# A change to a kernel

A Trainium2 kernel in raw Bass. Each change is traced through the code before it is run; then its result is given, and at the end why.

## The inputs

From the reference program:

~~~python
D_MODEL = 1024
BATCH = 1
SEQ = 512
DEPTH = 1
CHUNK = 64
N_META = 16
Q_BLOCK = 128
EPS = 1e-6
GLA_HEADS = 4
GLA_DK = 64
GLA_DV = 128
GLA_GATE_RANK = 16
GLA_TAU = 16.0
GLA_QK = GLA_HEADS * GLA_DK
GLA_VW = GLA_HEADS * GLA_DV
MLA_HEADS = 4
MLA_Q_RANK = 256
MLA_KV_RANK = 128
MLA_NOPE = 128
MLA_ROPE = 64
MLA_V = 128
MLA_OUT = MLA_HEADS * MLA_V
ROPE_BASE = 10000.0
D_MIX = GLA_VW + MLA_OUT
IN_WIDTHS = (GLA_QK, GLA_QK, GLA_VW, GLA_VW, GLA_GATE_RANK, MLA_Q_RANK, MLA_KV_RANK, MLA_ROPE)
D_IN = sum(IN_WIDTHS)
N_GROUPS = 8
EXPERTS_PER_GROUP = 8
N_EXPERTS = N_GROUPS * EXPERTS_PER_GROUP
TOP_K = 2
D_EXPERT = 512
MOE_BLOCK = 128
HG_HEADS = 8
HG_DK = 64
HG_DV = 64
HG_WIDTH = HG_HEADS * HG_DK
CONV_WIDTH = 512
CONV_K = 3
N_BRANCH = 2
PEER_HEADS = 8
PEER_NKEYS = 128
PEER_N = PEER_NKEYS * PEER_NKEYS
PEER_QDIM = 256
PEER_HALF = PEER_QDIM // 2
PEER_TOPK = 16
PEER_BLOCK = 128
IN_SPLITS = [HG_WIDTH] * 4 + [CONV_WIDTH] * 3 + [N_BRANCH * D_MODEL]
def setup_inputs(seed=0):
    out = dict(first_inputs(seed))
    for name, value in second_inputs(seed + 1).items():
        if name != "x":
            out[name + "_2"] = value
    return out
def setup_inputs(seed=0):
    import zlib
    import numpy as np
    out = dict(_drawn_inputs(seed))
    spreads = {}
    factors = {'mla_q_norm': 4.65,
     'mla_kv_norm': 3.791,
     'router_group_b': 11.61,
     'router_expert_b': 12.656,
     'hg_lb_logits_2': 4.142,
     'hg_out_norm_g_2': 12.171,
     'norm_final_g_2': 23.859,
     'gla_b_a': 3.236,
     'gla_out_norm': 6.238,
     'ffn_norm': 3.574,
     'norm_ffn_g_2': 10.805}
    for name, (base, spread) in spreads.items():
        noise = np.random.default_rng([zlib.crc32(name.encode()), seed]).standard_normal(out[name].shape)
        drawn = base * np.exp(spread * noise) if base else spread * noise
        out[name] = __import__('jax').numpy.asarray(drawn.astype(out[name].dtype))
    for name, factor in factors.items():
        out[name] = (out[name] * factor).astype(out[name].dtype)
    return out
~~~

## The kernel

This version passes the check below. Parts that the changes do not touch are left out, as marked.

~~~python
import math
from contextlib import ExitStack
import numpy as np
import concourse.bass as bass
from concourse import mybir
F32 = mybir.dt.float32
U32 = mybir.dt.uint32
I32 = mybir.dt.int32
ACT = mybir.ActivationFunctionType
ALU = mybir.AluOpType
AX = mybir.AxisListType
P = 128
D = 1024
KD = D // P
# ... lines 15 to 17 left out
NT = SEQ // P
# ... lines 19 to 21 left out
HT = SEQ // 2
FIRST, SECOND = slice(META, META + HT), slice(META + HT, L)
# ... lines 24 to 37 left out
KH = HG_W // P
PEER_H, NKEYS, TOPK = 8, 128, 16
RING = 10
# ... lines 41 to 44 left out
    at = 0
# ... lines 46 to 54 left out
        self.engine, self.sem, self.n = engine, sem, 0
# ... lines 56 to 59 left out
class Core:
# ... lines 61 to 64 left out
    def sem(self, name):
        self.sems.append(self.nc.alloc_semaphore(name=name))
        return self.sems[-1]
    def lasting(self, name):
        return self.nc.alloc_semaphore(name="lasting_" + name)
# ... lines 70 to 73 left out
    def sb(self, name, shape, dt=F32):
        return self.stack.enter_context(self.nc.sbuf_tensor("sb_" + name, shape, dt))
# ... lines 76 to 85 left out
    def sb(self, name, shape, dt=F32):
        return self.stack.enter_context(self.core.nc.sbuf_tensor(f"{self.name}_{name}", shape, dt))
    def sem(self, name):
        return self.core.sem(f"{self.name}_{name}")
# ... lines 90 to 93 left out
        self.rows = core.sb("rows", [P, KD, 512])
# ... lines 95 to 111 left out
    core.ident = core.sb("ident", [P, P])
# ... lines 113 to 115 left out
FIRST_JOBS = ("T11", "T0", "T1", "T2", "T3", "V4", "V0", "V1", "V2", "V3", "MU", "T10", "T8", "T9", "T4", "T5",
# ... lines 117 to 121 left out
def first_mixer(core, A, y):
    nc, ps, vec, ident = core.nc, core.psum, core.vec, core.ident
    PAIRS, NC, HALF = 2, SEQ // CHUNK, L // 2
# ... lines 125 to 161 left out
        p_ps, mx, ex, pn, t_ps, t_out, pv_ps, pv_out = (
            st.sem(n) for n in ("psc", "mx", "ex", "pn", "tp", "to", "pvp", "pvo"))
        w_tile, w_ready, w_used, turns = core.w.tiles, core.w.ready, core.w.summed, core.w.turns
        core.w.turns += len(FIRST_TILES) // U
        at = {name: n for n, name in enumerate(FIRST_JOBS)}
# ... lines 167 to 576 left out
                        dve.scalar_tensor_tensor(out=xn[:, k, c], in0=h[:, k, c], scalar=vec[:, VEC["mix"]][:, k:k + 1],
                                                 in1=n_rs[:, c], op0=ALU.mult, op1=ALU.mult).then_inc(xn_ready, 1)
# ... lines 579 to 683 left out
                def normalize(n):
                    dve.wait_ge(ex, n + 1)
                    step(dve.reciprocal(stat[:, 3, n:n + 1], stat[:, 2, n:n + 1]))
                    c = keys_of(n)
                    dve.tensor_scalar(prob[:, n % 3, 0:c], prob[:, n % 3, 0:c], stat[:, 3, n:n + 1], None, ALU.mult).then_inc(pn, 1)
# ... lines 689 to 694 left out
def route(core, A, y, wr, landed, gathered, T_rows, gates, block_tok, spill):
    nc, ps, ident, h = core.nc, core.psum, core.ident, core.h
    NS = SPILL + 1
# ... lines 698 to 704 left out
        rows = core.w.rows[:].rearrange("p (i b) c -> p i (b c)", b=2)
# ... lines 706 to 717 left out
        ex = st.sb("ex", [P, NS + 1])
# ... lines 719 to 724 left out
        pick, both = room(0, [2, NT, N_EXPERTS]), room(512, [NT, N_EXPERTS])
# ... lines 726 to 954 left out
def experts(core, A, wr, landed, gathered, got, work, T_rows, Y_rows, block_tok, spill):
    nc, ps, ident = core.nc, core.psum, core.ident
    F, RING, PAIRS = D_EXPERT, MOE_RING, N_EXPERTS // 2
# ... lines 958 to 970 left out
        used = [st.sem(n) for n in ("gate", "up", "down")]
# ... lines 972 to 1015 left out
        def result_out(act, u, n, wait):
            act.wait_ge(used[DOWN], n + 1)
            act.wait_ge(stored[u], wait)
            for b in range(2):
                act.activation(yo[:, u, b * 512:(b + 1) * 512], ps[:, 6 + b], ACT.Copy).then_inc(yo_ready, 1)
# ... lines 1021 to 1143 left out
    nc, ps, ident, vec, h, xn = core.nc, core.psum, core.ident, core.vec, core.h, core.y
# ... lines 1145 to 1153 left out
        (weighed, mixed, t_ps, added, squared, gains_ready, summed, plain, inv4, root4) = (
            st.sem(n) for n in ("weighed", "mixed", "tps", "added", "sq", "gains", "sum", "plain", "inv4", "root4"))
# ... lines 1156 to 1205 left out
                def add(i):
                    dve.wait_ge(t_ps, i + 1)
                    dve.tensor_tensor(tile(h, i), tile(h, i), ps[:, 2 * i:2 * i + 2].rearrange("p b (k c) -> p (b k) c", c=P),
                                      ALU.add).then_inc(added, 1)
# ... lines 1210 to 1262 left out
    conv = [A["w_in2b"][part * KH + p] for p in range(KH) for part in (1, 2, 0)]
# ... lines 1264 to 1271 left out
def second_mixer(core, A, ya1, halo):
    nc, ps, vec, ident = core.nc, core.psum, core.vec, core.ident
    NC, NL = SEQ // CHUNK, len(LEVELS) + 1
    with core.stage("mix2") as st:
# ... lines 1276 to 1286 left out
        ga = st.sb("ga", [P, KD, SEQ])
        eb, kd = ga[:, 0:KH], ga[:, KH:KD]
        F = st.sb("F", [P, 2, KH, SEQ])
        Q, K = st.sb("Q", [P, 2, KH, SEQ]), st.sb("K", [P, 2, KH, SEQ])
# ... lines 1291 to 1309 left out
        FQG, GA, CONV, GB, BR, OUT = 0, 12, 20, 32, 40, 48
# ... lines 1311 to 1314 left out
        with nc.Block() as block:
# ... lines 1316 to 1330 left out
            def _(pe):
                def product(n):
                    pe.wait_ge(w_ready[n % U], 16 * (turns + n // U + 1))
                    turn = bank_turn(n)
# ... lines 1335 to 1355 left out
                def updates():
                    pe.wait_ge(kt_out, NT)
                    pe.wait_ge(copied, 2 * KH + NT)
                    for j in range(NC - 1):
                        i, r = j // 2, slice(CHUNK * (j % 2), CHUNK * (j % 2) + CHUNK)
                        for hd in range(HG_H):
                            c = slice(HG_D * hd, HG_D * hd + HG_D)
                            o = slice(HG_D * (hd % 2), HG_D * (hd % 2) + HG_D)
                            at = (j // 2 % 2) * 256 + (hd // 2) * HG_D
                            last = nc.tensor.matmul(ps[o, 2 * (j % 2) + j // 4, at:at + HG_D], kdt[r, i, c], v[r, i, c], start=True, stop=True)
                    last.then_inc(u_ps, 1)
                def level(n, tiles=range(NT)):
# ... lines 1368 to 1372 left out
                    for i in tiles:
# ... lines 1374 to 1377 left out
                        for hd in range(HG_H):
                            r = slice(64 * (hd % 2), 64 * (hd % 2) + 64)
                            kk = K[r, n % 2, hd // 2, c] if n < NL - 1 else k[r, hd // 2, c]
# ... lines 1381 to 1384 left out
                def outputs():
                    pe.wait_ge(s_out, 2 * NL * NT)
                    for p in range(KH):
                        for i in range(NT):
                            for half in range(2):
# ... lines 1390 to 1393 left out
                                for j in (2 * i, 2 * i + 1):
                                    last = nc.tensor.matmul(ps[r, p, j * CHUNK:(j + 1) * CHUNK], state[r, p, j],
                                                            qe[r, p, j * CHUNK:(j + 1) * CHUNK], start=False, stop=j % 2 == 1,
                                                            skip_group_check=True)
                        last.then_inc(o_ps, 1)
                def sums(p):
# ... lines 1400 to 1584 left out
            def _(dve):
# ... lines 1586 to 1646 left out
                for j in range(NC - 1):
                    at = (j // 2 % 2) * 256
# ... lines 1649 to 1697 left out
                dve.sem_inc(next_inv, 1)
# ... lines 1699 to 1701 left out
QUERIES = 2 * PEER_H
# ... lines 1703 to 1722 stand in the diff
    if name == "query":
        return A["w_query"][m % QUERIES]
# ... lines 1725 to 1729 left out
def peer(core, A, late, halo, out):
    nc, ps, ident, h = core.nc, core.psum, core.ident, core.h
    hn = core.y
# ... lines 1733 to 1741 stand in the diff
        q = st.sb("q", [P, 2, HT])
        near = st.sb("near", [P, H, 2, 2 * NKEYS])
# ... lines 1744 to 1748 left out
        square = st.sb("square", [P, 2, K * K])
        cand, cand2, hit = square[:, 0], square[:, 1], square[:].rearrange("p s (a b) -> p s a b", b=K)
# ... lines 1751 to 1762 stand in the diff
        hr = core.w.rows[:].rearrange("p (i b) c -> p i (b c)", b=2)
# ... lines 1764 to 1794 stand in the diff
                def result_out(i):
                    sp.wait_ge(done, i + 1)
# ... lines 1797 to 1812 stand in the diff
                    sp.dma_start(out[NT - 1][:, 512 * c:512 * (c + 1)], res[:, 512 * c:512 * (c + 1)]).then_inc(saved, 16)
                sp.wait_ge(saved, 16 * NT + 16)
            @block.gpsimd
            def _(pool):
                for n in range(NT * PICKS):
                    g, slot = n // K, n % RING
                    i, j = tile_of(g), head_of(g) * K + n % K
# ... lines 1820 to 1826 stand in the diff
            @block.tensor
            def _(pe):
# ... lines 1829 to 1832 left out
                def query(m):
# ... lines 1834 to 1837 left out
                    if m == QUERIES:
                        pe.wait_ge(hn_ready, 1)
                    for k in range(KD):
# ... lines 1841 to 1873 stand in the diff
                                         start=k % 4 == 0, stop=False, skip_group_check=True)
# ... lines 1875 to 1914 left out
                def late_sum():
                    pe.wait_ge(added, KD)
                    pe.wait_ge(late_sq, KD)
# ... lines 1918 to 1945 stand in the diff
                            late_sum()
                        elif name == "conv":
# ... lines 1948 to 1950 left out
                        elif m < OUT:
                            branches(m - BR)
# ... lines 1953 to 1971 stand in the diff
                    n = place_of["query", 2 * r + 1]
# ... lines 1973 to 1975 left out
                    act.activation(q[:].rearrange("p s c -> p (s c)"), ps[:, 4], ACT.Copy).then_inc(q_out, 1)
# ... lines 1977 to 1983 stand in the diff
                    act.wait_ge(w_used[n % U], turns + n // U + 1)
                    if x >= 3:
                        act.wait_ge(conv_done, x // 3)
                    act.activation(conv_c, ps[:, 6, 0:HT], ACT.Copy).then_inc(conv_copied, 1)
                def gate_out(m):
                    n = place_of["late", m]
                    act.wait_ge(w_used[n % U], turns + n // U + 1)
                    act.activation(ga[:, m] if m < KD else gb[:, m - KD], ps[:, 6 + m % 2, 0:HT], ACT.Copy).then_inc(gated, 1)
                def sigmoids(n):
                    act.wait_ge(gated, KD * (n + 1))
                    t, ready = ((ga, sig_a), (gb[:], sig_b))[n]
                    act.activation(t, t, ACT.Sigmoid).then_inc(ready, 1)
# ... lines 1996 to 2022 stand in the diff
                    if i >= 1:
                        act.wait_ge(saved, 16 * i)
                    act.activation(res.rearrange("p (b c) -> p b c", b=2),
                                   ps[:, BANK[i]:BANK[i] + 2], ACT.Square, accum_out=stat[:, i, 0:1]).then_inc(squared, 1)
                    act.wait_ge(meaned, i + 1)
                    act.activation(stat[:, i, 3:4], stat[:, i, 2:3], ACT.Sqrt).then_inc(rooted, 1)
                def last_gelu(x):
# ... lines 2030 to 2042 stand in the diff
                    act.wait_ge(saved, 16 * i)
                    for c in range(2):
                        act.wait_ge(half_sum, c + 1)
                        act.activation(res[:, 512 * c:512 * (c + 1)], ps[:, BANK[i] + c], ACT.Square,
                                       accum_out=tail[:, c:c + 1]).then_inc(half_squared, 1)
# ... lines 2048 to 2090 stand in the diff
                last_squares()
            @block.vector
            def _(dve):
                step = Chain(dve, own)
                dve.tensor_tensor(hn[:, :, 0:HT], hn[:, :, 0:HT], first_rs.unsqueeze(1).to_broadcast([P, KD, HT]), ALU.mult).then_inc(scaled, 1)
# ... lines 2096 to 2107 left out
                def experts_found(g):
# ... lines 2109 to 2113 left out
                    dve.sem_inc(e_in, 1)
                def picks_found(g):
                    i, h = tile_of(g), head_of(g)
                    step(dve.tensor_copy(idf[:], idx[:]))
                    step(dve.tensor_scalar(part[:, 0], pos[:], 4, None, ALU.logical_shift_right))
# ... lines 2119 to 2156 stand in the diff
                    dve.wait_ge(half_squared, 1)
# ... lines 2158 to 2164 left out
                    for c in range(2):
                        dve.scalar_tensor_tensor(out=res[:, 512 * c:512 * (c + 1)], in0=ps[:, BANK[i] + c],
                                                 scalar=stat[:, i, 3:4], in1=gain[:, 512 * c:512 * (c + 1)],
                                                 op0=ALU.mult, op1=ALU.mult).then_inc(done, 1)
# ... lines 2169 to 2177 stand in the diff
                    step(dve.tensor_scalar(stat[:, i, 1:2], stat[:, i, 0:1], 1.0 / D, EPS, ALU.mult, ALU.add))
                    step(dve.reciprocal(stat[:, i, 2:3], stat[:, i, 1:2]))
                    dve.sem_inc(meaned, 1)
                    dve.wait_ge(rooted, i + 1)
                    for c in range(2):
                        last = dve.scalar_tensor_tensor(out=res[:, 512 * c:512 * (c + 1)], in0=ps[:, BANK[i] + c],
                                                        scalar=stat[:, i, 3:4], in1=gain[:, 512 * c:512 * (c + 1)],
                                                        op0=ALU.mult, op1=ALU.mult)
                    step(last)
                    dve.sem_inc(done, 1)
                def convolved(p):
                    n, w = place_of["conv", 3 * p + 2], core.vec[:, VEC["conv"]]
                    dve.wait_ge(conv_copied, p + 1)
                    dve.wait_ge(w_used[n % U], turns + n // U + 1)
                    dve.tensor_copy(cc[:, 0:2], halo[:, p])
                    step(dve.tensor_tensor(cc[:, 2:], conv_c, ps[:, 7, 0:HT], ALU.mult))
                    step(dve.tensor_scalar(yb1[:, p], cc[:, 2:], w[:, 2 * KH + p:2 * KH + p + 1], None, ALU.mult))
                    for back in (1, 2):
                        tap = (2 - back) * KH + p
                        step(dve.scalar_tensor_tensor(out=yb1[:, p], in0=cc[:, 2 - back:2 - back + HT], scalar=w[:, tap:tap + 1], in1=yb1[:, p],
                                                      op0=ALU.mult, op1=ALU.add))
                    dve.tensor_tensor(yb1[:, p], yb1[:, p], ps[:, 7, HT:], ALU.mult).then_inc(conv_done, 1)
                def merge(m):
                    n = place_of["late", BR + m]
                    if m == 0:
                        dve.wait_ge(sig_a, 1)
                        dve.wait_ge(sig_b, 1)
                    dve.wait_ge(w_used[n % U], turns + n // U + 1)
                    dve.tensor_tensor(ga[:, m], ga[:, m], ps[:, 6 + m % 2, 0:HT], ALU.mult)
                    step(dve.tensor_tensor(gb[:, m], gb[:, m], ps[:, 6 + m % 2, HT:], ALU.mult))
                    dve.tensor_tensor(ga[:, m], ga[:, m], gb[:, m], ALU.add).then_inc(merged, 1)
                def add(m):
                    n = place_of["late", OUT + m]
                    dve.wait_ge(w_used[n % U], turns + n // U + 1)
                    dve.tensor_tensor(h[:, m, SECOND], h[:, m, SECOND], ps[:, 6 + m % 2, 0:HT], ALU.add).then_inc(added, 1)
                def normalize():
                    dve.wait_ge(late_ss, 1)
                    step(dve.tensor_scalar(mean, ps[:, 6, 0:HT], 1.0 / D, EPS, ALU.mult, ALU.add))
                    step(dve.reciprocal(mean, mean))
                    dve.sem_inc(late_inv, 1)
                def normalized():
# ... lines 2219 to 2223 left out
                    dve.sem_inc(hn_ready, 1)
                for g in range(2):
# ... lines 2226 to 2254 stand in the diff
        core = Core(nc, stack)
# ... lines 2256 to 2259 left out
        with core.stage("second") as st:
            late = st.sb("late", [P, 2, KH, HT])
# ... lines 2262 to 2272 left out
def constants():
# ... lines 2274 to 2293 left out
    c["reset_main"] = np.broadcast_to(starts[MAIN], (P, SEQ))
# ... lines 2295 to 2300 stand in the diff
    order = np.zeros(P, np.float32)
    for slot in range(P):
# ... lines 2303 to 2365 left out
~~~

## The check

Each version is built for the chip and then run in the instruction-level simulator with its race detector on. The run must end, and the outputs must be finite and agree with the reference within bounds. A version can fail by a data race, a semaphore race, a deadlock, NaN or inf, wrong values, a read of memory that it has not written, or a refusal by the build. The simulator fills memory that was never written with NaN and refuses most reads of bytes that still belong to an earlier tile.

## Change 1, to the kernel above

~~~diff
--- before.py
+++ after.py
@@ -1703,20 +1703,24 @@
 GA, GB, BR, OUT = (KD * n for n in range(4))
 LATE = 4 * KD
 JOBS_AT = {}
+FAN, PART = 4, 32
+BATCH = FAN
+BATCHES = NT * PEER_H * TOPK // BATCH
+PER = TOPK // BATCH
 def _jobs():
-    for g in range(10):
-        JOBS_AT.setdefault(8 * g, []).append(("query", 6 + g))
-        if g % 2:
-            JOBS_AT.setdefault(8 * g + 4, []).append(("scores", 3 + g // 2))
+    for r in range(3, PEER_H):
+        JOBS_AT.setdefault(PER * (r - 3), []).append(("query", 2 * r))
+        JOBS_AT.setdefault(PER * (r - 3) + 1, []).append(("query", 2 * r + 1))
+        JOBS_AT.setdefault(PER * (r - 3) + 2, []).append(("scores", r))
     for j in range(3 * KH + LATE):
-        JOBS_AT.setdefault(4 + 7 * j // 4, []).append(("conv", j) if j < 3 * KH else ("late", j - 3 * KH))
-    JOBS_AT.setdefault(82, []).append(("late_sum", 0))
+        JOBS_AT.setdefault(2 + 7 * j // 8, []).append(("conv", j) if j < 3 * KH else ("late", j - 3 * KH))
+    JOBS_AT.setdefault(41, []).append(("late_sum", 0))
     for h in range(PEER_H):
-        JOBS_AT.setdefault(92 + 16 * h, []).append(("query", QUERIES + 2 * h))
-        JOBS_AT.setdefault(96 + 16 * h, []).append(("query", QUERIES + 2 * h + 1))
-        JOBS_AT.setdefault(100 + 16 * h, []).append(("scores", PEER_H + h))
-    for b, job in ((90, ("rows", 2)), (94, ("rows", 3)), (98, ("residual", 2)), (128, ("residual", 3))):
-        JOBS_AT.setdefault(b, []).append(job)
+        JOBS_AT.setdefault(46 + PER * h, []).append(("query", QUERIES + 2 * h))
+        JOBS_AT.setdefault(47 + PER * h, []).append(("query", QUERIES + 2 * h + 1))
+        JOBS_AT.setdefault(48 + PER * h, []).append(("scores", PEER_H + h))
+    JOBS_AT.setdefault(52, []).append(("residual", 2))
+    JOBS_AT.setdefault(76, []).append(("residual", 3))
 _jobs()
 TILES_ORDER = [("query", m) for m in range(2, 6)] + [job for b in sorted(JOBS_AT) for job in JOBS_AT[b] if job[0] in ("query", "conv", "late")]
 def late_weights(A, name, m):
@@ -1733,9 +1737,9 @@
     xn = core.y[:, :, HT:]
     H, K = PEER_H, TOPK
     LOW = -3.0e38
-    PICKS, BATCH, GROUPS = H * K, 2, 2 * NT * PEER_H // 2
-    BATCHES, PER = NT * PICKS // BATCH, K // BATCH
-    DIAGS = 4
+    PICKS, GROUPS = H * K, NT * PEER_H
+    TILE = PICKS // BATCH
+    BLOCKS = 4
     with core.stage("peer") as st:
         ring = st.sb("ring", [P, RING, 2 * D])
         keys = st.sb("keys", [P, 2 * H, NKEYS])
@@ -1751,12 +1755,13 @@
         top, pos = st.sb("top", [P, K]), st.sb("pos", [P, K], U32)
         part, pf = st.sb("part", [P, 2, K], U32), st.sb("pf", [P, 2, K])
         found = st.sb("found", [P, 2, K])
-        which = st.sb("which", [P, K])
         ex, sums = st.sb("ex", [P, 2, K]), st.sb("sums", [P, GROUPS, 2])
+        own_pick = st.sb("own_pick", [P, 2, 2, K])
         pick = st.sb("pick", [P, NT, PICKS], U32)
         gate, dots = st.sb("gate", [P, NT, PICKS]), st.sb("dots", [P, NT, PICKS])
-        acts, mix = st.sb("acts", [P, DIAGS, BATCH]), st.sb("mix", [P, DIAGS, BATCH])
-        diag = st.sb("diag", [P, DIAGS, BATCH, P])
+        acts, mix = st.sb("acts", [P, BLOCKS, BATCH]), st.sb("mix", [P, BLOCKS, BATCH])
+        block_of = st.sb("block", [P, BLOCKS, BATCH, PART])
+        spread = st.sb("spread", [P, PART])
         stat = st.sb("stat", [P, NT, 4])
         cc, conv_c = gb[:, 0:2].rearrange("p k c -> p (k c)")[:, 0:2 + HT], gb[:, 2]
         conv_copied, conv_done = st.sem("convc"), st.sem("convd")
@@ -1764,31 +1769,39 @@
         gain = gb[:, 0:KD // 2].rearrange("p k c -> p (k c)")
         res = late[:, 0].rearrange("p k c -> p (k c)")
         ya1, yb1 = late[:, 0], late[:, 1]
-        ga = hr[:, 2:4].rearrange("p i (k c) -> p (i k) c", c=HT)
+        ga = h[:, :, FIRST]
         sqn = gb
         mean, rs = ya1[:, 0], ya1[:, 1]
         place_of = {job: n for n, job in enumerate(TILES_ORDER)}
         first_keys, first_q, first_rs, _ = first_search(core)
         scaled = st.sem("scaled")
-        BANK = (0, 2, 6, 0)
+        BANK = (0, 2, 0, 2)
+        ROW_BANKS = ((0, 1, 2, 3, 6, 7), (4,), (6, 7), (6, 7))
         (loaded, own, q_out, s_ps, s_out, r_ps, r_out, picked, e_in, e_out, dotted, gelued, mixed, diagonal, spent,
          squared, meaned, rooted, done, saved, gain_in, gated, sig_a, sig_b, merged, added, late_sq, late_ss, late_inv,
          late_root, hn_ready) = (
             st.sem(n) for n in ("ld", "own", "qo", "sp", "so", "rp", "ro", "pick", "ei", "eo", "dot", "gelu", "mix",
                                 "diag", "spent", "sq", "mean", "root", "done", "saved", "gain", "gated", "sga", "sgb", "merged", "added", "lsq", "lss", "linv",
             "lroot", "hn"))
+        which_ready, gate_ready, turned, taken = (st.sem(n) for n in ("which", "gatev", "turned", "taken"))
         landed = [st.sem(f"row{n}") for n in range(RING)]
         half_sum, half_squared = st.sem("hsum"), st.sem("hsq")
         tail = st.sb("tail", [P, 4])
         LAST = BATCHES - 1
+        SQUARES_AT = (47, 2 * TILE + 2, 3 * TILE + 2)
         w_ready, w_used, turns = core.w.ready, core.w.summed, core.w.turns
         def tile_of(g):
-            return 2 * (g // (2 * H)) + g % 2
+            return g // H
         def head_of(g):
-            return g % (2 * H) // 2
+            return g % H
         def place(b):
             g = b // PER
             return tile_of(g), head_of(g) * K + b % PER * BATCH
+        SCORED = [("scores", r) for r in range(3)]
+        for b in range(BATCHES):
+            SCORED += [job for job in JOBS_AT.get(b, ()) if job[0] == "scores"]
+        def turns_before(b):
+            return min(GROUPS, 2 + max(0, (b + PER - 3) // PER))
         with nc.Block() as block:
             @block.sync
             def _(sp):
@@ -1797,16 +1810,17 @@
                     sp.dma_start(out[i], res).then_inc(saved, 16)
                 sp.dma_start(keys[:], A["keys"]).then_inc(loaded, 16)
                 sp.dma_start(io[:], A["iota16"]).then_inc(loaded, 16)
+                sp.dma_start(spread[:], A["spread"]).then_inc(loaded, 16)
                 for n, (name, m) in enumerate(TILES_ORDER):
                     if n >= U:
                         if (name, m) == ("query", QUERIES):
                             sp.wait_ge(hn_ready, 1)
                             sp.dma_start(gain, A["final2_rows"]).then_inc(gain_in, 16)
-                        if (name, m) == ("query", QUERIES + 10):
+                        if (name, m) == ("query", QUERIES + 8):
                             result_out(0)
-                            result_out(1)
                         sp.wait_ge(w_used[n % U], turns + n // U)
                         sp.dma_start(core.w.tiles[:, n % U], late_weights(A, name, m)).then_inc(w_ready[n % U], 16)
+                result_out(1)
                 result_out(2)
                 for c in range(2):
                     sp.wait_ge(done, NT + c)
@@ -1820,7 +1834,7 @@
                     if n % K == 0:
                         pool.wait_ge(picked, g + 1)
                     if n >= RING:
-                        pool.wait_ge(spent, n - RING + 1)
+                        pool.wait_ge(spent, (n - RING) // BATCH + 1)
                     pool.indirect_dma_start(out=ring[:, slot], out_offset=None, in_=A["peer_uv"],
                                             in_offset=bass.IndirectOffsetOnAxis(ap=pick[:, i, j:j + 1], axis=0)
                                             ).then_inc(landed[slot], 16)
@@ -1841,33 +1855,59 @@
                         last = nc.tensor.matmul(ps[:, 4, side * HT:(side + 1) * HT], core.w.tiles[:, u, k],
                                                 hn[:, k, half * HT:(half + 1) * HT], start=k == 0, stop=k == KD - 1)
                     last.then_inc(w_used[u], 1)
-                def scores(r):
+                def scores(r, taken_before):
                     if r == 1:
-                        pe.wait_ge(loaded, 32)
+                        pe.wait_ge(loaded, 48)
                     if r >= 1:
                         pe.wait_ge(q_out, r)
                         pe.wait_ge(s_out, r)
+                    if taken_before:
+                        pe.wait_ge(picked, taken_before)
+                        pe.wait_ge(taken, taken_before)
                     for s in range(2):
                         for i in range(2):
                             qs, ks = (q[:, s], keys[:, 2 * (r % H) + s]) if r else (first_q[:, s], first_keys[:, s])
                             last = nc.tensor.matmul(ps[:, 5, (2 * s + i) * P:(2 * s + i + 1) * P], qs[:, i * P:(i + 1) * P],
                                                     ks, start=True, stop=True)
                     last.then_inc(s_ps, 1)
-                def rows(i, bank):
+                def turn(g, scored, parts=(0, 1)):
+                    if 0 in parts:
+                        pe.wait_ge(s_out, scored)
+                        if g >= 1:
+                            pe.wait_ge(picked, g)
+                            pe.wait_ge(taken, g)
+                        pe.wait_ge(which_ready, g + 1)
+                    if 1 in parts:
+                        pe.wait_ge(gate_ready, g + 1)
+                    if parts == (1,):
+                        pe.wait_ge(picked, 1)
+                    n0, n1 = parts[0], parts[-1] + 1
+                    for a in range(FAN):
+                        for kk in range(FAN):
+                            o = ps[PART * kk:PART * kk + PART, 5, 0:2 * K].rearrange("p (s c a) -> p s c a", s=2, a=FAN)
+                            src = own_pick[:, g % 2].rearrange("p s (c k) -> p s c k", k=FAN)
+                            last = nc.tensor.matmul(o[:, n0:n1, :, a], ident[:, PART * a:PART * a + PART], src[:, n0:n1, :, kk],
+                                                    start=True, stop=True)
+                    last.then_inc(turned, len(parts))
+                def rows(i, step):
+                    banks = ROW_BANKS[i]
+                    if i >= 2 and step == 0:
+                        pe.wait_ge(hn_ready, 1)
+                        pe.wait_ge(late_inv, 1)
+                    if step >= len(banks):
+                        pe.wait_ge(r_out, 8 * i + step - len(banks) + 1)
+                    a, c = step // 2, step % 2
+                    bank = banks[step % len(banks)]
+                    for k in range(4 * c, 4 * c + 4):
+                        src = hn[:, k, i * P + PART * a:i * P + PART * (a + 1)]
+                        for kk in range(FAN):
+                            last = nc.tensor.matmul(ps[PART * kk:PART * (kk + 1), bank, (k % 4) * P:(k % 4 + 1) * P], src, ident[:],
+                                                    start=True, stop=True)
+                    last.then_inc(r_ps, 1)
+                def residual(i):
                     if i >= 2:
                         pe.wait_ge(hn_ready, 1)
-                        pe.wait_ge(late_inv, 1)
-                    if i == 3:
-                        pe.wait_ge(r_out, 6)
-                    for k in range(KD):
-                        last = nc.tensor.transpose(ps[:, bank + k // 4, (k % 4) * P:(k % 4 + 1) * P],
-                                                   hn[:, k, i * P:(i + 1) * P], ident[:])
-                    last.then_inc(r_ps, 1)
-                def residual(i):
-                    if i == 2:
-                        pe.wait_ge(r_out, 8)
-                    if i == 3:
-                        pe.wait_ge(done, 1)
+                        pe.wait_ge(done, i - 1)
                     for k in range(KD):
                         nc.tensor.matmul(ps[:, BANK[i] + k // 4, (k % 4) * P:(k % 4 + 1) * P],
                                          h[:, k, META + i * P:META + (i + 1) * P], ident[:],
@@ -1918,28 +1958,62 @@
                     for m in range(KD):
                         last = nc.tensor.matmul(ps[:, 6, 0:HT], core.ones[:], sqn[:, m], start=m == 0, stop=m == KD - 1)
                     last.then_inc(late_ss, 1)
-                scores(0)
+                def mixing(b):
+                    i, j = place(b)
+                    pe.wait_ge(diagonal, BATCH * (b + 1))
+                    for c in range(2):
+                        for a in range(FAN):
+                            slot = (b * BATCH + a) % RING
+                            last = nc.tensor.matmul(ps[PART * a:PART * a + PART, BANK[i] + c], block_of[:, b % BLOCKS, a],
+                                                    ring[:, slot, D + 512 * c:D + 512 * (c + 1)],
+                                                    start=False, stop=j + BATCH == PICKS, skip_group_check=True)
+                    last.then_inc(spent, 1)
+                def last_mixing():
+                    i = NT - 1
+                    for a in range(FAN):
+                        pe.wait_ge(diagonal, BATCH * LAST + a + 1)
+                        slot = (LAST * BATCH + a) % RING
+                        for c in range(2):
+                            last = nc.tensor.matmul(ps[PART * a:PART * a + PART, BANK[i] + c], block_of[:, LAST % BLOCKS, a],
+                                                    ring[:, slot, D + 512 * c:D + 512 * (c + 1)],
+                                                    start=False, stop=True, skip_group_check=True)
+                            if a == FAN - 1:
+                                last.then_inc(half_sum, 1)
+                scores(0, 0)
                 pe.wait_ge(scaled, 1)
-                rows(0, 0)
-                rows(1, 2)
+                for step in range(6):
+                    rows(0, step)
                 query(2)
+                turn(0, 1, (0,))
+                turn(0, 1, (1,))
                 query(3)
-                pe.wait_ge(r_out, 4)
+                for step in range(6, 8):
+                    rows(0, step)
+                pe.wait_ge(r_out, 8)
                 residual(0)
                 residual(1)
-                scores(1)
+                scores(1, 1)
                 query(4)
                 query(5)
-                scores(2)
+                turn(1, 2)
+                scores(2, 2)
+                scored = 3
                 for b in range(BATCHES):
-                    i, j = place(b)
+                    if b % PER == 3 and b // PER + 2 < GROUPS:
+                        turn(b // PER + 2, scored)
+                    i = b // TILE
+                    if b % TILE == TILE - 1 and i + 1 < NT:
+                        for step in range(3):
+                            rows(i + 1, step)
+                    if b % TILE == 0 and i >= 1:
+                        for step in range(3, 8):
+                            rows(i, step)
                     for name, m in JOBS_AT.get(b, ()):
                         if name == "query":
                             query(m)
                         elif name == "scores":
-                            scores(m)
-                        elif name == "rows":
-                            rows(m, 6)
+                            scores(m, turns_before(b))
+                            scored += 1
                         elif name == "residual":
                             residual(m)
                         elif name == "late_sum":
@@ -1953,19 +2027,8 @@
                         else:
                             result(m - OUT)
                     if b < LAST:
-                        pe.wait_ge(diagonal, BATCH * (b + 1))
-                    for x in range(BATCH):
-                        if b == LAST:
-                            pe.wait_ge(diagonal, BATCH * b + x + 1)
-                        slot = (b * BATCH + x) % RING
-                        end = j + x == PICKS - 1
-                        for c in range(2):
-                            last = nc.tensor.matmul(ps[:, BANK[i] + c], diag[:, b % DIAGS, x], ring[:, slot, D + 512 * c:D + 512 * (c + 1)],
-                                                    start=False, stop=end, skip_group_check=True)
-                            if b == LAST and x == BATCH - 1:
-                                last.then_inc(half_sum, 1)
-                        if b < LAST:
-                            last.then_inc(spent, 1)
+                        mixing(b)
+                last_mixing()
             @block.scalar
             def _(act):
                 def query_out(r):
@@ -1977,7 +2040,7 @@
                 def scores_out(r):
                     act.wait_ge(s_ps, r + 1)
                     if r >= H:
-                        act.wait_ge(picked, 2 * (r - H) + 2)
+                        act.wait_ge(picked, r + 1)
                     act.activation(near[:, r % H].rearrange("p s c -> p (s c)"), ps[:, 5], ACT.Copy).then_inc(s_out, 1)
                 def conv_out(x):
                     n = place_of["conv", x]
@@ -1996,27 +2059,32 @@
                 def late_square(m):
                     act.wait_ge(added, m + 1)
                     act.activation(sqn[:, m], h[:, m, SECOND], ACT.Square).then_inc(late_sq, 1)
-                def rows_out(i, bank):
-                    act.wait_ge(r_ps, i + 1)
-                    for c in range(2):
-                        act.activation(hr[:, i, 512 * c:512 * (c + 1)], ps[:, bank + c], ACT.Copy).then_inc(r_out, 1)
+                def rows_out(i, step):
+                    a, c = step // 2, step % 2
+                    if i >= 1:
+                        act.wait_ge(dotted, PICKS * i - FAN + a + 1)
+                    act.wait_ge(r_ps, 8 * i + step + 1)
+                    bank = ROW_BANKS[i][step % len(ROW_BANKS[i])]
+                    act.activation(hr[:, a, 512 * c:512 * (c + 1)], ps[:, bank], ACT.Copy).then_inc(r_out, 1)
                 def exponentials(g):
                     act.wait_ge(e_in, g + 1)
                     act.activation(ex[:, g % 2], ex[:, g % 2], ACT.Exp, accum_out=sums[:, g, 0:1]).then_inc(e_out, 1)
                 def gelu(b):
                     i, j = place(b)
                     act.wait_ge(dotted, BATCH * (b + 1))
-                    if b >= DIAGS:
-                        act.wait_ge(mixed, b - DIAGS + 1)
-                    act.activation(acts[:, b % DIAGS], dots[:, i, j:j + BATCH], ACT.Gelu).then_inc(gelued, 1)
+                    if b >= BLOCKS:
+                        act.wait_ge(mixed, b - BLOCKS + 1)
+                    act.activation(acts[:, b % BLOCKS], dots[:, i, j:j + BATCH], ACT.Gelu).then_inc(gelued, 1)
                 def diagonals(b):
                     act.wait_ge(mixed, b + 1)
-                    if b >= DIAGS:
-                        act.wait_ge(spent, BATCH * (b - DIAGS + 1))
+                    if b == 0:
+                        act.wait_ge(loaded, 48)
+                    if b >= BLOCKS:
+                        act.wait_ge(spent, b - BLOCKS + 1)
                     for x in range(BATCH):
-                        act.activation(diag[:, b % DIAGS, x], ident[:], ACT.Copy, scale=mix[:, b % DIAGS, x:x + 1]).then_inc(diagonal, 1)
+                        act.activation(block_of[:, b % BLOCKS, x], spread[:], ACT.Copy, scale=mix[:, b % BLOCKS, x:x + 1]).then_inc(diagonal, 1)
                 def squares(i):
-                    act.wait_ge(spent, PICKS * (2 * (i // 2) + 2) - (K if i % 2 == 0 else 0))
+                    act.wait_ge(spent, TILE * (i + 1))
                     if i == 0:
                         act.wait_ge(hn_ready, 1)
                         act.wait_ge(gain_in, 16)
@@ -2030,13 +2098,13 @@
                     i, j = place(LAST)
                     act.wait_ge(dotted, BATCH * LAST + x + 1)
                     if x == 0:
-                        act.wait_ge(mixed, LAST - DIAGS + 1)
-                    act.activation(acts[:, LAST % DIAGS, x:x + 1], dots[:, i, j + x:j + x + 1], ACT.Gelu).then_inc(gelued, 1)
+                        act.wait_ge(mixed, LAST - BLOCKS + 1)
+                    act.activation(acts[:, LAST % BLOCKS, x:x + 1], dots[:, i, j + x:j + x + 1], ACT.Gelu).then_inc(gelued, 1)
                 def last_diagonal(x):
                     act.wait_ge(mixed, LAST + x + 1)
                     if x == 0:
-                        act.wait_ge(spent, BATCH * (LAST - DIAGS + 1))
-                    act.activation(diag[:, LAST % DIAGS, x], ident[:], ACT.Copy, scale=mix[:, LAST % DIAGS, x:x + 1]).then_inc(diagonal, 1)
+                        act.wait_ge(spent, LAST - BLOCKS + 1)
+                    act.activation(block_of[:, LAST % BLOCKS, x], spread[:], ACT.Copy, scale=mix[:, LAST % BLOCKS, x:x + 1]).then_inc(diagonal, 1)
                 def last_squares():
                     i = NT - 1
                     act.activation(stat[:, i, 3:4], stat[:, 0, 2:3], ACT.Sqrt)
@@ -2048,43 +2116,49 @@
                     act.wait_ge(meaned, i + 1)
                     act.activation(stat[:, i, 3:4], stat[:, i, 2:3], ACT.Sqrt).then_inc(rooted, 1)
                 scores_out(0)
-                rows_out(0, 0)
-                rows_out(1, 2)
+                for step in range(6):
+                    rows_out(0, step)
                 exponentials(0)
                 query_out(1)
+                for step in range(6, 8):
+                    rows_out(0, step)
+                scores_out(1)
                 exponentials(1)
-                scores_out(1)
                 query_out(2)
                 scores_out(2)
                 for b in range(BATCHES):
-                    g, at = b // PER, b % PER
+                    g, at, i = b // PER, b % PER, b // TILE
                     if b >= 1:
                         diagonals(b - 1)
-                    if b < LAST:
-                        gelu(b)
-                    for name, m in JOBS_AT.get(b - 2, ()):
+                    for name, m in JOBS_AT.get(b - 1, ()):
                         if name == "query" and m % 2 == 1:
                             query_out(m // 2)
                         elif name == "scores":
                             scores_out(m)
-                        elif name == "rows":
-                            rows_out(m, 6)
                         elif name == "conv" and m % 3 == 0:
                             conv_out(m)
                         elif name == "late" and m < BR:
                             gate_out(m)
                             if m % KD == KD - 1:
                                 sigmoids(m // KD)
-                    for name, m in JOBS_AT.get(b - 4, ()):
+                    if b % TILE == TILE - 1 and i + 1 < NT:
+                        for step in range(3):
+                            rows_out(i + 1, step)
+                    if b % TILE == 0 and i >= 1:
+                        for step in range(3, 8):
+                            rows_out(i, step)
+                    if b < LAST:
+                        gelu(b)
+                    for name, m in JOBS_AT.get(b - 2, ()):
                         if name == "late" and m >= OUT:
                             late_square(m - OUT)
                         elif name == "late_sum":
                             act.wait_ge(late_inv, 1)
                             act.activation(rs, mean, ACT.Sqrt).then_inc(late_root, 1)
-                    if at == PER // 2 and g + 2 < GROUPS:
+                    if at == 2 and g + 2 < GROUPS:
                         exponentials(g + 2)
-                    if g in (15, 16, 31) and at == 2:
-                        squares({15: 0, 16: 1, 31: 2}[g])
+                    if b in SQUARES_AT:
+                        squares(SQUARES_AT.index(b))
                 for x in range(BATCH):
                     last_gelu(x)
                     last_diagonal(x)
@@ -2119,38 +2193,58 @@
                     step(dve.tensor_scalar(part[:, 1], pos[:], K - 1, None, ALU.bitwise_and))
                     step(dve.tensor_copy(pf[:], part[:]))
                     if g == 0:
-                        dve.wait_ge(loaded, 32)
+                        dve.wait_ge(loaded, 48)
                     flat = hit.rearrange("p s a b -> p (s a) b")
                     step(dve.tensor_tensor(flat, pf[:].rearrange("p s k -> p (s k)").unsqueeze(2).to_broadcast([P, 2 * K, K]),
                                            io[:].unsqueeze(1).to_broadcast([P, 2 * K, K]), ALU.is_equal))
                     step(dve.tensor_tensor(hit, hit, idf[:].unsqueeze(2).to_broadcast([P, 2, K, K]), ALU.mult))
                     step(dve.tensor_reduce(found[:].rearrange("p s k -> p (s k)"), flat, AX.X, ALU.add))
-                    step(dve.scalar_tensor_tensor(out=which[:], in0=found[:, 0], scalar=float(NKEYS), in1=found[:, 1],
-                                                  op0=ALU.mult, op1=ALU.add))
-                    dve.tensor_copy(pick[:, i, h * K:(h + 1) * K], which[:]).then_inc(picked, 1)
+                    if g >= 2:
+                        dve.wait_ge(turned, 2 * (g - 1))
+                    dve.scalar_tensor_tensor(out=own_pick[:, g % 2, 0], in0=found[:, 0], scalar=float(NKEYS), in1=found[:, 1],
+                                             op0=ALU.mult, op1=ALU.add).then_inc(which_ready, 1)
                     dve.wait_ge(e_out, g + 1)
                     step(dve.reciprocal(sums[:, g, 1:2], sums[:, g, 0:1]))
-                    step(dve.tensor_scalar(gate[:, i, h * K:(h + 1) * K], ex[:, g % 2], sums[:, g, 1:2], None, ALU.mult))
+                    dve.tensor_scalar(own_pick[:, g % 2, 1], ex[:, g % 2], sums[:, g, 1:2], None, ALU.mult).then_inc(gate_ready, 1)
+                def picks_taken(g):
+                    i, h = tile_of(g), head_of(g)
+                    dve.wait_ge(turned, 2 * g + 1 if g == 0 else 2 * g + 2)
+                    dve.tensor_copy(pick[:, i, h * K:(h + 1) * K], ps[:, 5, 0:K]).then_inc(picked, 1)
+                def gates_taken(g):
+                    i, h = tile_of(g), head_of(g)
+                    dve.wait_ge(turned, 2 * g + 2)
+                    dve.tensor_copy(gate[:, i, h * K:(h + 1) * K], ps[:, 5, K:2 * K]).then_inc(taken, 1)
                 def products(b):
                     i, j = place(b)
-                    if b % PER == 0:
-                        dve.wait_ge(r_out, 2 * i + 2)
                     for x in range(BATCH):
                         n = b * BATCH + x
                         if b == LAST and x == 0:
                             mixing(b - 1)
+                        if b % TILE == 0:
+                            dve.wait_ge(r_out, 8 * i + 2 * x + 2)
                         dve.wait_ge(landed[n % RING], 16 * (n // RING + 1))
-                        dve.tensor_tensor_reduce(ring[:, n % RING, 0:D], ring[:, n % RING, 0:D], hr[:, i], 1.0, 0.0, ALU.mult, ALU.add,
+                        dve.tensor_tensor_reduce(ring[:, n % RING, 0:D], ring[:, n % RING, 0:D], hr[:, x], 1.0, 0.0, ALU.mult, ALU.add,
                                                  dots[:, i, j + x:j + x + 1]).then_inc(dotted, 1)
                         if b == LAST:
                             last_mixing(x)
                         elif x == 0 and b >= 1:
                             mixing(b - 1)
+                            evictions(b - 1)
+                def evictions(b):
+                    for name, m in JOBS_AT.get(b, ()):
+                        if name == "conv" and m % 3 == 2:
+                            convolved(m // 3)
+                        elif name == "late" and BR <= m < OUT:
+                            merge(m - BR)
+                        elif name == "late" and m >= OUT:
+                            add(m - OUT)
+                        elif name == "late_sum":
+                            normalize()
                 def last_mixing(x):
                     i, j = place(LAST)
                     dve.wait_ge(gelued, LAST + x + 1)
-                    dve.wait_ge(diagonal, BATCH * (LAST - DIAGS + 1))
-                    dve.tensor_tensor(mix[:, LAST % DIAGS, x:x + 1], acts[:, LAST % DIAGS, x:x + 1], gate[:, i, j + x:j + x + 1],
+                    dve.wait_ge(diagonal, BATCH * (LAST - BLOCKS + 1))
+                    dve.tensor_tensor(mix[:, LAST % BLOCKS, x:x + 1], acts[:, LAST % BLOCKS, x:x + 1], gate[:, i, j + x:j + x + 1],
                                       ALU.mult).then_inc(mixed, 1)
                 def last_finish():
                     i = NT - 1
@@ -2169,9 +2263,11 @@
                 def mixing(b):
                     i, j = place(b)
                     dve.wait_ge(gelued, b + 1)
-                    if b >= DIAGS:
-                        dve.wait_ge(diagonal, BATCH * (b - DIAGS + 1))
-                    dve.tensor_tensor(mix[:, b % DIAGS], acts[:, b % DIAGS], gate[:, i, j:j + BATCH],
+                    if b % PER == 0:
+                        dve.wait_ge(taken, b // PER + 1)
+                    if b >= BLOCKS:
+                        dve.wait_ge(diagonal, BATCH * (b - BLOCKS + 1))
+                    dve.tensor_tensor(mix[:, b % BLOCKS], acts[:, b % BLOCKS], gate[:, i, j:j + BATCH],
                                       ALU.mult).then_inc(mixed, 1)
                 def finish(i):
                     dve.wait_ge(squared, i + 1)
@@ -2226,29 +2322,25 @@
                     keys_found(g)
                     experts_found(g)
                     picks_found(g)
+                    picks_taken(g)
+                    gates_taken(g)
                 for b in range(BATCHES):
                     g, at = b // PER, b % PER
                     products(b)
+                    if b - 1 in SQUARES_AT:
+                        finish(SQUARES_AT.index(b - 1))
                     if g + 2 < GROUPS:
-                        if at == 1:
+                        if at == 0:
                             keys_found(g + 2)
-                        elif at == 3:
+                        elif at == 1:
                             experts_found(g + 2)
-                        elif at == 5:
+                        elif at == 2:
                             picks_found(g + 2)
-                    for name, m in JOBS_AT.get(b - 2, ()):
-                        if name == "conv" and m % 3 == 2:
-                            convolved(m // 3)
-                        elif name == "late" and BR <= m < OUT:
-                            merge(m - BR)
-                        elif name == "late" and m >= OUT:
-                            add(m - OUT)
-                        elif name == "late_sum":
-                            normalize()
-                    if ("late_sum", 0) in JOBS_AT.get(b - 5, ()):
+                        else:
+                            picks_taken(g + 2)
+                            gates_taken(g + 2)
+                    if ("late_sum", 0) in JOBS_AT.get(b - 2, ()):
                         normalized()
-                    if g in (15, 16, 31) and at == 3:
-                        finish({15: 0, 16: 1, 31: 2}[g])
                 last_finish()
 def program(nc, A, out):
     with ExitStack() as stack:
@@ -2295,6 +2387,7 @@
     masks = [(s // (2 * m) == t // (2 * m)) & (s % (2 * m) < m) & (t % (2 * m) >= m) for m in LEVELS] + [s == t]
     c["level_masks"] = np.stack(masks, axis=1).astype(np.uint32)
     c["head_pairs"] = (s // HG_D == t // HG_D).astype(np.float32)
+    c["spread"] = (s % PART == np.arange(PART)[None, :]).astype(np.float32)
     c["iota16"] = np.broadcast_to(np.arange(TOPK, dtype=np.float32), (P, TOPK))
     c["before"] = (s < t).astype(np.float32)
     c["iota128"] = np.broadcast_to(np.arange(P, dtype=np.float32), (P, P))
~~~

### Trace

1. The diff, in order.
   - Module level: FAN=4, PART=32, BATCH=4, BATCHES=128, PER=4, and a new JOBS_AT.
   - Buffers: `which` and `diag` go; `own_pick`, `block_of` and `spread` arrive.
   - `ga` moves to `h[:, :, FIRST]`; BANK becomes (0,2,0,2), with a new ROW_BANKS.
   - Semaphores `which_ready`, `gate_ready`, `turned` and `taken` are added. `tile_of` and `head_of` walk one tile at a time.
   - SP: one more `loaded` DMA, and result_out is moved. Pool: `spent` counts batches.
   - PE: scores, turn, rows, residual, mixing and last_mixing. ACT: rows_out, diagonals, squares and the job lag. DVE: picks_taken, gates_taken, evictions and finish.
   - Constant `spread` is added.

2. Layout. `turn` puts own_pick[32a+q, s, 4c+kk] into partition 32kk+q, column 4c+a. `rows` puts token 32a+q into partitions 32kk+q of hr[:, a]. `products` pairs ring slot x with hr[:, x], so x=a is consistent. `mixing` contracts block_of (spread[p,q] = p%32==q, times mix) into ps[32a:32a+32], summing four kk. Head h, batch c, part a sits at column 16h+4c+a, which `place` and `pick[:, i, j:j+1]` both use. The arithmetic is that of the reference.

3. Operands. The matmuls have K=128 and M=32, with outputs starting at partitions 0/32/64/96, which the Trainium skill lists as legal column tiles. Pick numbers up to 16383 are fp32 and multiplied by a 0/1 identity. `turned` rises by len(parts), which is 2 on one instruction. The skill speaks of compute semaphores going up by 1, while DMAs use 16 through the same call; nothing printed refuses 2, so this remains a small build risk.

4. Space. diag was 4096 bytes and block_of is 2048; spread adds 128 and own_pick 256, while which gave back 64. The stage shrinks.

5. Accumulation bits. residual starts with k%4==0, clearing its bank in all quadrants, and then sets all 512 columns. mixing adds with start=False in quadrant a. Does any start=True hit banks 0-3 afterwards? rows(0) uses 0,1,2,3,6,7, and `pe.wait_ge(r_out, 8)` precedes residual(0). rows(1) uses bank 4; rows(2) and rows(3) use 6 and 7. No accumulation is broken.

6. Bank 5. scores fills it, ACT copies it, and turn rewrites columns 0:32 after `pe.wait_ge(s_out, scored)`. DVE reads after `turned`. The next scores waits picked and taken. For r=3 at b=2, turns_before gives 2, and turns 0 and 1 are issued. At b=18 it gives 6, with the last turn g=5 at b=15. At b=48 it gives 2+49//4=14, with the last turn g=13 at b=47. In the split turn(0), part 1 waits picked 1, so PE does not write during the DVE read. No bank conflict.

7. own_pick slot g%2 waits turned ≥ 2(g-1), exactly the count after turn g-2. `gate` is written by DVE and read by DVE, and mixing at b%4==0 waits taken b//4+1. `ex` slot reuse follows gates_taken, which lies behind gate_ready. Closed.

8. Ring. n=10 waits spent 1 (rows 0..3 consumed), n=14 waits 2, n=4b+3 waits b-1. DVE at batch b therefore needs PE mixing(b-2) only. Slot 0 is rewritten after batch 0, and landed waits 16*(n//10+1). Correct.

9. Blocks. gelu(b) waits mixed b-3, mixing(b) waits diagonal 4(b-3), diagonals(b) waits spent b-3. Last: gelued and mixed are 127 before the tail, and waits run 128..131; last_diagonal waits spent 124; PE last_mixing waits diagonal 509..512. half_sum comes from the a=3 matmuls, and matmuls complete in order.

10. Deadlock at an ordinary batch. PE at b=4r-10 (scores r) waits q_out r, given by ACT iteration b after diagonals(b-1), which needs mixed b. DVE gives it after the first product of batch b, needing gelued b and spent b-2. All are available. Turn at b=3 waits s_out 4: ACT iteration 3 runs scores_out(3) before gelu(3), and needs only mixed 3. which_ready 3 comes from DVE iteration 2, whose e_out 3 is ACT at==2. No cycle.

11. Evictions. Conv 8 and 9 share b=9. DVE convolved(2) runs at batch 10 after mixing(9); ACT conv_out(9) waits conv_done 3 at its iteration 10, after diagonals(9). Row n=40 needs spent 8, done. Late jobs end at b=39; add(7) is at DVE 40, late_square(7) at ACT 41, late_sum at PE 41, normalize at DVE 42, the Sqrt at ACT 43, normalized at DVE 43. Query 16 is at 46. Ordered.

12. Tile turnover. PE b=31 issues rows(1,0..2); step 1 waits r_out 9. ACT rows_out(1,0) waits dotted 125 (n=124), step 2 waits 126 (n=125), reached past mixing(30) and evictions(30). hr[:, a] is overwritten only after its last product. DVE b=32, x=0 waits r_out 10; x=1 waits 12, which ACT gives after diagonals(31). PE issues rows 3..7 after mixing(31), whose diagonals precede them on ACT. Is bank 4 still holding query output at b=31? query_out(7) was ACT iteration 18, before diagonals PE has already waited for. Closed.

13. Results. squares(0) at ACT 47, finish(0) at DVE 48, residual(2) at 52 waits done 1. squares(1) at 66 waits saved 16 from result_out(0), placed before loading query 24. finish(1) is at 67, residual(3) at 76 waits done 2. squares(2) at 98 waits saved 32, result_out(1) after the load loop. `done` then reads 3, 4, 5.

14. `ga` in h FIRST: residual(0) and (1) read those columns; gate_out(0) writes after w_used of a later PE job (b=12), and matmuls are in order. Residuals 2 and 3 read SECOND. hr[:, 2:4] is now written early, but only after scores_out(0) and `scaled`, so first_search data there would already be consumed.

15. Startup: ACT order scores_out(1), exponentials(1) now matches g=1 being head 1. PE reaches scores(1) after r_out 8 and taken 1, both given before ACT blocks. `loaded` waits became 48 on PE, DVE and ACT. The s_out wait inside keys_found is left out; if it counted g//2 it would be too weak for tile 0, but that line is unseen.

16. Weighing: the riskiest new access is the sharing of bank 5 by scores, turn, ACT and DVE, closed by `pe.wait_ge(taken, taken_before)` and `pe.wait_ge(s_out, scored)`. Remaining doubts are the unseen keys_found wait and the increment of 2. The forecast is that the version passes.

Verdict before the run: it passes the check (chance of passing: 77 in 100).

### Result

The version passed the check. It also gave the right result on a Trainium2 chip.

## Why change 1 passed

A near version failed with a semaphore race:

~~~text
SemaphoreRace: DVE (I-14989) waits for semaphore $112 peer_ld >= 32, which can be met by SP (I-8010) (incremented it to 16), SP (I-8011) (incremented it to 32) and also by SP (I-8011) (incremented it to 32), SP (I-8012) (incremented it to 48): on hardware the wait may pass after either.
~~~

From that version to this one (the hunks that bear on the fault; 10 others are left out):

~~~diff
--- before.py
+++ after.py
@@ -2190,5 +2194,5 @@
                     step(dve.tensor_copy(pf[:], part[:]))
                     if g == 0:
-                        dve.wait_ge(loaded, 32)
+                        dve.wait_ge(loaded, 48)
                     flat = hit.rearrange("p s a b -> p (s a) b")
                     step(dve.tensor_tensor(flat, pf[:].rearrange("p s k -> p (s k)").unsqueeze(2).to_broadcast([P, 2 * K, K]),
~~~

The change adds a third DMA on one semaphore: `sp.dma_start(spread[:], A["spread"]).then_inc(loaded, 16)`, after those of `keys` and `iota16`. The easiest break is a reader left with the old total. DVE reads `io` in `picks_found(0)`, guarded by `dve.wait_ge(loaded, 48)`. PE waits 48 before `scores(1)` and ACT waits 48 before reading `spread`. With three increments of 16, 48 means all three have landed.

The near version kept `dve.wait_ge(loaded, 32)` there. Its message reports that `peer_ld >= 32` can be met by I-8010 with I-8011, and also by I-8011 with I-8012. These are likely the three loads in issue order. The second pairing leaves out the first load. The Trainium skill gives the rule: completion is not FIFO per issuing engine, each DMA's 16 is counted by engines finishing independently, and one DMA's early completions can fill another's count. On a chip, 32 therefore need not cover `io`. What stale data would have resulted was not run.

The other delicate place is bank 5, shared by scores and turns. `pe.wait_ge(picked, taken_before)` with `pe.wait_ge(taken, taken_before)` holds scores back until both DVE copies finish; `pe.wait_ge(s_out, scored)` holds turns until ACT has copied. The near run stopped at `loaded`, so its message says nothing about bank 5.

The trace in hindsight. Step 15 closed the place where the near version failed, by noting that the `loaded` waits became 48 on PE, DVE and ACT; it did not spell out that 32 of 48 is ambiguous. Step 6 closed bank 5 with counts that recount correctly: 2, 6 and 14 turns before b=2, 18 and 48.

The pass settles two doubts for this kernel: `last.then_inc(turned, len(parts))` with 2 was accepted and ran, and the unseen wait in `keys_found` served the new head order. Step 15 on that wait, and step 14 on where `first_search` keeps its data, rested on left-out lines. The trace did not check `act.wait_ge(picked, r + 1)`, which keeps `near[:, 0]` until group 8 is picked when r=8.

To carry over. When a change adds a DMA to a semaphore that other loads already share, recount every wait on it on every engine: an old total below the new sum can be met without the load that the reader needs, unless the added DMA's increment is ordered after that wait or after the increments that the wait counts.
